# A change to a kernel

A Trainium2 kernel in raw Bass. Each change is traced through the code before it is run; then its result is given, and at the end why.

## The inputs

From the reference program:

~~~python
D_MODEL = 1024
BATCH = 1
SEQ = 512
DEPTH = 2
N_MIXERS = 3
D_FF = 2816
LN_EPS = 1e-5
ALPHA = (2 * DEPTH) ** 0.25
BETA = (8 * DEPTH) ** -0.25
GRID_W = 64
NA_HEADS = 16
NA_HEAD_DIM = D_MODEL // NA_HEADS
NA_ROWS = 8
NA_COLS = 16
NA_QB = 16
HGRN_HEAD_DIM = 128
HGRN_HEADS = D_MODEL // HGRN_HEAD_DIM
HGRN_CHUNK = 64
S5_GROUP_CH = 16
S5_STATE = 64
S5_GROUPS = D_MODEL // S5_GROUP_CH
S5_GROUP_BLOCK = 16
N_NA_LAYERS = (DEPTH + N_MIXERS - 1) // N_MIXERS
N_HGRN_LAYERS = (DEPTH + N_MIXERS - 2) // N_MIXERS
N_S5_LAYERS = (DEPTH + N_MIXERS - 3) // N_MIXERS
kernel_name = 'hybrid_na_hgrn2_s5_macaron_deepnorm_encoder'
_drawn_inputs = setup_inputs
def setup_inputs(seed: int = 0) -> dict:
    key = jax.random.key(seed)
    ks = jax.random.split(key, 24)
    d = D_MODEL
    def nrm(k, shape, s):
        return jax.random.normal(k, shape, jnp.float32) * s
    s5_shape = (N_S5_LAYERS, 2, S5_GROUPS, S5_STATE)
    n_idx = jnp.arange(S5_STATE, dtype=jnp.float32)
    return {
        'x': nrm(ks[0], (BATCH, SEQ, d), 1.0),
        'c': nrm(ks[1], (BATCH, d), 1.0),
        'ada_w': nrm(ks[2], (DEPTH, d, 9 * d), d ** -0.5),
        'ada_b': nrm(ks[3], (DEPTH, 9 * d), 0.01),
        'ln_g': 1.0 + nrm(ks[4], (DEPTH, 3, d), 0.01),
        'ln_b': nrm(ks[5], (DEPTH, 3, d), 0.01),
        'ffn_w_in': nrm(ks[6], (DEPTH, 2, d, 2 * D_FF), d ** -0.5),
        'ffn_w_out': nrm(ks[7], (DEPTH, 2, D_FF, d), BETA * D_FF ** -0.5),
        'na_w_qkv': nrm(ks[8], (N_NA_LAYERS, d, 3 * d), d ** -0.5),
        'na_rpb': nrm(ks[9], (N_NA_LAYERS, NA_HEADS, 2 * NA_ROWS - 1, 2 * NA_COLS - 1), 0.1),
        'na_w_out': nrm(ks[10], (N_NA_LAYERS, d, d), BETA * d ** -0.5),
        'hgrn_w_in': nrm(ks[11], (N_HGRN_LAYERS, d, 5 * d), d ** -0.5),
        'hgrn_lb_logits': nrm(ks[12], (2, DEPTH, d), 0.1),
        'hgrn_norm_g': 1.0 + nrm(ks[13], (N_HGRN_LAYERS, d), 0.01),
        'hgrn_w_out': nrm(ks[14], (N_HGRN_LAYERS, d, d), BETA * d ** -0.5),
        's5_a_re': -0.5 + nrm(ks[15], s5_shape, 0.01),
        's5_a_im': math.pi * n_idx + nrm(ks[16], s5_shape, 0.01),
        's5_log_dt': jax.random.uniform(ks[17], (N_S5_LAYERS, 2, S5_GROUPS), jnp.float32, math.log(1e-3), math.log(1e-1)),
        's5_b_re': nrm(ks[18], (N_S5_LAYERS, S5_GROUPS, S5_STATE, S5_GROUP_CH), (2 * S5_GROUP_CH) ** -0.5),
        's5_b_im': nrm(ks[19], (N_S5_LAYERS, S5_GROUPS, S5_STATE, S5_GROUP_CH), (2 * S5_GROUP_CH) ** -0.5),
        's5_c_re': nrm(ks[20], (N_S5_LAYERS, S5_GROUPS, S5_GROUP_CH, S5_STATE), S5_STATE ** -0.5),
        's5_c_im': nrm(ks[21], (N_S5_LAYERS, S5_GROUPS, S5_GROUP_CH, S5_STATE), S5_STATE ** -0.5),
        's5_d': nrm(ks[22], (N_S5_LAYERS, d), 1.0),
        's5_w_out': nrm(ks[23], (N_S5_LAYERS, d, 2 * d), BETA * d ** -0.5),
    }
def setup_inputs(seed=0):
    import zlib
    import numpy as np
    out = dict(_drawn_inputs(seed))
    spreads = {}
    factors = {'ada_b': 7.337, 'na_rpb': 8.0, 'hgrn_lb_logits': 8.0, 'hgrn_norm_g': 8.0}
    for name, (base, spread) in spreads.items():
        noise = np.random.default_rng([zlib.crc32(name.encode()), seed]).standard_normal(out[name].shape)
        drawn = base * np.exp(spread * noise) if base else spread * noise
        out[name] = jnp.asarray(drawn.astype(out[name].dtype))
    for name, factor in factors.items():
        out[name] = (out[name] * factor).astype(out[name].dtype)
    return out
~~~

## The kernel

This version passes the check below. Parts that the changes do not touch are left out, as marked.

~~~python
from contextlib import ExitStack
import concourse.bass as bass
from concourse import mybir
class Phase:
    def __init__(self, kind, iters, body, kt, ffn=None, layer=None, sub=None, half=None, tile0=0, mixer=None, last=False,
                 per_tile=1, ln=None):
        self.kind, self.iters, self.body, self.kt = kind, iters, body, kt
        self.ffn, self.layer, self.sub, self.half, self.tile0 = ffn, layer, sub, half, tile0
        self.mixer, self.last, self.per_tile, self.ln = mixer, last, per_tile, ln
        self.ada = None
class AdaRide:
    def __init__(self, n, ride0, layer, half0, start=0):
        self.n, self.ride0, self.layer, self.half0, self.start = n, ride0, layer, half0, start
P = 128
# ... lines 15 to 21 left out
T = 512
D = 1024
KT = D // P
F = 2816
FT = F // P
LAYERS = 2
MODS = 9
EPS = 1e-5
ALPHA = (2 * LAYERS) ** 0.25
GRID = 64
ROWS = T // GRID
NA_HEADS = 16
# ... lines 34 to 41 left out
RPB_R, RPB_C = 15, 31
TAB_C = 64
# ... lines 44 to 46 left out
HG_BANK = [0, 1, 2, 0, 1]
MIX_OUT_BANK = [[0, 1, 2, 4], [5, 0, 1, 2]]
CH = 64
NCH = T // CH
HALF_PAIRS = [12, 10]
NLN = 6
PIPELINED = ("na", "hg")
# ... lines 54 to 59 stand in the diff
        self.w_lo_done = sem("w_lo_done")
        self.unit_done = sem("unit_done")
        self.pair_free = sem("pair_free")
        self.silu_done = sem("silu_done")
        self.g32_done = sem("g32_done")
# ... lines 65 to 81 left out
        self.cent_done = sem("cent_done")
        self.pool_cent_done = sem("pool_cent_done")
        self.norm_done = sem("norm_done")
        self.h_hi_done = sem("h_hi_done")
        self.h32_done = sem("h32_done")
# ... lines 87 to 92 stand in the diff
        self.silu_c = sem("silu_c")
        self.lb_act = sem("lb_act")
        self.cols = sem("cols")
        self.x_loaded = sem("x_loaded")
        self.xt_mm = sem("xt_mm")
        self.xt_done = sem("xt_done")
        self.ada_step = sem("ada_step")
        self.acc_out_ready = sem("acc_out_ready")
        self.ada_reduced = sem("ada_reduced")
        self.mods_taken = sem("mods_taken")
        self.fin_done = sem("fin_done")
        self.fin_mm = sem("fin_mm")
# ... lines 105 to 107 left out
        self.tab_zero = sem("tab_zero")
        self.tab_init = sem("tab_init")
        self.tab_in = sem("tab_in")
# ... lines 111 to 159 left out
        self.hrstd_done = sem("hrstd_done")
        self.n1_done = sem("n1_done")
        self.n2_done = sem("n2_done")
        self.hhi_done = sem("hhi_done")
        self.ho_ready = sem("ho_ready")
# ... lines 165 to 171 stand in the diff
    phases = []
    def add(**k):
        phases.append(Phase(**k))
    for ffn in range(4):
        layer, sub = ffn // 2, ffn % 2
        for half, pairs in enumerate(HALF_PAIRS):
            add(kind="in", ffn=ffn, layer=layer, sub=sub, half=half, iters=pairs // 2, body=4, kt=KT, tile0=half * HALF_PAIRS[0])
            add(kind="out", ffn=ffn, layer=layer, sub=sub, half=half, iters=KT // 2, body=4, kt=pairs // 2, tile0=half * HALF_PAIRS[0],
                last=half == 1, per_tile=2, ln=[0, 2, 3, 5][ffn])
# ... lines 181 to 186 left out
    half, ride = [4, 0], 0
    for m, (n, layer, start) in enumerate(((0, 0, 0), (1, 0, 0), (2, 0, 1), (6, 1, 0), (7, 1, 0), (8, 1, 0), (11, 1, 1))):
        phases[n].ada = AdaRide(m, ride - start, layer, half[layer] - start, start)
# ... lines 190 to 194 left out
    for n, ph in enumerate(phases):
        ph.n = n
        ph.u0, ph.p0, ph.y0, ph.t0 = unit, pair, otile, stat
        ph.uses, ph.last_user = list(uses), list(last_user)
# ... lines 199 to 210 left out
def build(nc, x_in, c_in, ada_w, ada_b, ln_g, ln_b, ffn_w_in, ffn_w_out, na_w_qkv, na_rpb, na_w_out,
          hgrn_w_in, hgrn_lb_logits, hgrn_norm_g, hgrn_w_out, out):
    phases = plan_phases()
    ctx = ExitStack()
    with ctx:
        def sb(name, shape, dt=F32, where=ctx):
            return where.enter_context(nc.sbuf_tensor(name, shape, dt))
        sb("lead", [P, 96])
        x = sb("x", [P, KT, T])
        h_hi = sb("h_hi", [P, KT, T], F32R)
        h_lo = sb("h_lo", [P, KT, T], F32R)
        raw = [sb(f"raw{s}", [P, KT, P]) for s in range(4)]
        w_hi = [sb(f"w_hi{s}", [P, KT, P], F32R) for s in range(4)]
        w_lo = [sb(f"w_lo{s}", [P, KT, P], F32R) for s in range(4)]
        zt = [sb(f"zt{i}", [P, T]) for i in range(2)]
        sq = sb("sq", [P, T])
        zsum = sb("zsum", [P, T])
# ... lines 228 to 231 left out
        ident = sb("ident", [P, P])
        mean_w = sb("mean_w", [P, P])
        head_w = sb("head_w", [P, P])
        one = sb("one", [P, 1])
        warm = sb("warm", [P, 1])
        eps_col = sb("eps_col", [P, 1])
        vec = sb("vec", [P, 3, P])
        c_silu = sb("c_silu", [P, KT])
        mods = sb("mods", [P, LAYERS, MODS, KT])
        A = sb("A", [P, NLN, KT])
        B = sb("B", [P, NLN, KT])
        M = sb("M", [P, NLN, KT])
        AG = sb("AG", [P, NLN, KT])
        AB = sb("AB", [P, NLN, KT])
        lb = sb("lb", [P, 2, KT])
        lb1 = sb("lb1", [P, 2, KT])
        small = sb("small", [P, 4, 2 * KT])
        sb("gap", [P, 112])
# ... lines 250 to 256 stand in the diff
            g_hi = sb("g_hi", [P, HALF_PAIRS[0], T], F32R, where=reg)
            g_lo = sb("g_lo", [P, HALF_PAIRS[0], T], F32R, where=reg)
# ... lines 259 to 266 stand in the diff
            ona_lo = sb("ona_lo", [P, KT, T], F32R, where=reg)
            q_sb = sb("q_sb", [P, GRID, ROWS], where=reg)
            k_sb = sb("k_sb", [P, ROWS, GRID], where=reg)
            v_win = sb("v_win", [P, CB, ROWS, KW], where=reg)
            v_key = sb("v_key", [P, CB * 2, P], where=reg)
            tab = [sb(f"tab{i}", [P, ROWS, TAB_C], where=reg) for i in range(2)]
# ... lines 273 to 281 left out
        reg = ExitStack()
# ... lines 283 to 315 left out
        table = nc.dram_tensor("bias_rows", [NA_HEADS, RPB_R + 1, TAB_C], F32)
        ps = ctx.enter_context(nc.psum_tensor("ps", [P, 8, 512], F32))
        S = Semaphores(lambda name: ctx.enter_context(nc.semaphore(name)))
# ... lines 319 to 325 left out
        ada = ada_w.rearrange("l (k p) n -> l k p n", p=P)
        def unit_of(ph, i, s):
            return ph.u0 + ph.body * i + s
        def source(ph, i, s):
            if ph.kind == "in":
                col = (ph.tile0 + s // 2) * P + (F if s % 2 else 0)
# ... lines 332 to 349 left out
        def drive(eng, convert, finish, end, after, ride=None):
            for n, ph in enumerate(phases):
                def steps(i):
# ... lines 353 to 382 left out
        def g_base(ph):
            return phases[ph.n - 1].p0
        @block.sync
        def _(sp):
            def load(ph, i, s):
                slot_free(sp, S.w_lo_done, ph, i, s)
                if ph.kind == "hg" and s == 4 and isinstance(i, int):
                    sp.wait_ge(S.unit_done, ph.u0)
                sp.dma_start(raw[s][:, 0:ph.kt, :], source(ph, i, s)).then_inc(S.w_loaded[s], 16)
            def ada_loads(ph, i, s):
# ... lines 393 to 401 stand in the diff
                for hp in range(2):
                    if not isinstance(i, int):
                        sp.wait_ge(S.bias_done, i * 2 + hp - 1)
# ... lines 405 to 440 stand in the diff
                    for s in range(ph.body):
                        load(ph, i, s)
                        if ph.ada is not None:
                            ada_loads(ph, i, s)
                    if ph.kind == "na":
                        tab_loads(i)
                nxt = phases[n + 1] if n + 1 < len(phases) else None
                for s in range(4):
                    if nxt is not None and s < nxt.body:
                        load(nxt, 0, s)
                    if nxt is not None and nxt.ada is not None and nxt.ada.start == 0:
# ... lines 452 to 454 left out
            for t in range(T // P):
                sp.wait_ge(S.fin_left, t + 1)
                sp.wait_ge(S.fin_right, t + 1)
                sp.dma_start(out[0, t * P:(t + 1) * P, :], x_tok[:, t, :]).then_inc(S.out_done, 16)
            sp.wait_ge(S.out_done, 16 * (T // P))
        @block.scalar
        def _(act):
            def convert(ph, i, s):
                act.wait_ge(S.w_loaded[s], lot(ph, i, s))
                slot_free(act, S.unit_done, ph, i, s)
                nc.scalar.activation(w_hi[s][:, 0:ph.kt, :], raw[s][:, 0:ph.kt, :], ACT.Copy).then_inc(S.w_hi_done, 1)
            def finish(ph, i, s):
                if ph.kind == "in" and s % 2 == 1:
                    pair = ph.p0 + s // 2 + i * 2
                    act.wait_ge(S.unit_done, unit_of(ph, i, s) + 1)
                    act.wait_ge(S.pair_free, pair + 1)
# ... lines 471 to 479 left out
                if ph.kind == "na":
                    if s == 0:
                        act.wait_ge(S.unit_done, unit_of(ph, i, s) + 1)
# ... lines 483 to 503 left out
            def hgrn_step(ph, i, s):
                later = not (isinstance(i, int) and i == 0)
                bank = ps[:, HG_BANK[s], :]
# ... lines 507 to 558 left out
            def hgrn_keys(j, d):
                act.wait_ge(S.kkt_mm, j * 2 + d + 1)
                nc.scalar.activation(kk_tok[d][:], ps[:, 3, :], ACT.Copy).then_inc(S.kkt_ready, 1)
# ... lines 562 to 564 left out
            def root(j, heads_gated):
# ... lines 566 to 569 left out
                nc.scalar.activation(q_sig[:], q_sig[:], ACT.Exp, scale=-0.5).then_inc(S.hrstd_done, 1)
# ... lines 571 to 576 left out
            def keys_turned(j):
# ... lines 578 to 580 left out
                nc.scalar.activation(v_key[:], ps[:, 5:7, :], ACT.Copy).then_inc(S.vkey_ready, 1)
            def second_turned(j):
                act.wait_ge(S.pt_mm, j * 2 + 2)
                nc.scalar.activation(p_key[1][:], ps[:, 5:7, :], ACT.Copy).then_inc(S.pt_ready1, 1)
            def end(ph, i):
                if ph.kind == "na" and isinstance(i, int) and i == ph.iters - 1:
                    keys_turned(i)
                    second_turned(i)
                if ph.kind == "hg" and isinstance(i, int) and i == ph.iters - 1:
                    for d in range(2):
# ... lines 591 to 598 stand in the diff
                    if n * KT + k >= 2:
                        act.wait_ge(S.h_ready, n * KT + k - 1)
                    nc.scalar.activation(h32[k % 2][:], x[:, k, :], ACT.Identity, bias=B[:, n, k:k + 1],
                                         scale=A[:, n, k:k + 1]).then_inc(S.h32_done, 1)
            def after(ph, nxt):
                if ph.kind != "out" or not ph.last:
                    return
                n = ph.ln
                if nxt is not None and nxt.body > 3:
                    convert(nxt, 0, 3)
# ... lines 609 to 611 left out
                nc.scalar.activation(mean[:], ps[:, 6, :], ACT.Copy).then_inc(S.mean_copied, 1)
                if n < NLN - 1:
                    make_h(n + 1)
                else:
                    for k in range(KT):
                        act.wait_ge(S.norm_done, (n + 1) * KT + k + 1)
                        nc.scalar.activation(x[:, k, :], x[:, k, :], ACT.Identity, bias=AB[:, n, k:k + 1],
                                             scale=AG[:, n, k:k + 1]).then_inc(S.fin_done, 1)
# ... lines 620 to 636 stand in the diff
            count = {"cols": 0}
            def col(ins):
                count["cols"] += 1
                ins.then_inc(S.cols, 1)
                dve.wait_ge(S.cols, count["cols"])
            def convert(ph, i, s):
                dve.wait_ge(S.w_hi_done, unit_of(ph, i, s) + 1)
                nc.vector.tensor_tensor(w_lo[s][:, 0:ph.kt, :], raw[s][:, 0:ph.kt, :], w_hi[s][:, 0:ph.kt, :].bitcast(F32),
                                        ALU.subtract).then_inc(S.w_lo_done, 1)
            def finish(ph, i, s):
                if ph.kind == "in" and s % 2 == 1:
# ... lines 648 to 650 left out
                    nc.vector.tensor_tensor(g32[par][:], s_tmp[par][:], ps[:, s, :], ALU.mult).then_inc(S.pair_free, 1)
                    dve.wait_ge(S.pair_free, pair + 3)
                    nc.vector.tensor_scalar(g_hi[:, bass.ds(i * 2 + par, 1)], g32[par][:], 1.0, None, ALU.mult).then_inc(S.g_hi_done, 1)
                    dve.wait_ge(S.g_hi_done, pair + 1)
                    nc.vector.tensor_tensor(g_lo[:, bass.ds(i * 2 + par, 1)], g32[par][:],
                                            g_hi[:, bass.ds(i * 2 + par, 1)].bitcast(F32), ALU.subtract).then_inc(S.g_ready, 1)
                if ph.kind == "out" and s % ph.per_tile == ph.per_tile - 1:
                    j = s // ph.per_tile
                    tile = i * (ph.body // ph.per_tile) + j
                    dve.wait_ge(S.unit_done, unit_of(ph, i, s) + 1)
                    m = M[:, ph.ln, :]
                    bank = MIX_OUT_BANK[i][s] if ph.mixer is not None else 4 + j % 2
                    xo = x[:, bass.ds(tile, 1)]
                    if not ph.last:
                        if ph.ln > 0:
                            dve.wait_ge(S.x_ready, KT * ph.ln)
                        nc.vector.scalar_tensor_tensor(out=xo, in0=ps[:, bank, :], scalar=m[:, bass.ds(tile, 1)], in1=xo,
                                                       op0=ALU.mult, op1=ALU.add).then_inc(S.y_read, 1)
                    else:
# ... lines 670 to 674 left out
                        nc.vector.scalar_tensor_tensor(out=zt[j % 2][:], in0=ps[:, bank, :], scalar=m[:, bass.ds(tile, 1)],
                                                       in1=xo, op0=ALU.mult, op1=ALU.add).then_inc(S.y_read, 1)
                        dve.wait_ge(S.y_read, tile + ph.y0 + 3)
                        nc.vector.tensor_scalar(xo, zt[j % 2][:], 1.0, None, ALU.mult).then_inc(S.x_copied, 1)
# ... lines 679 to 790 left out
            def decay(i, d):
# ... lines 792 to 800 left out
                last = (CH - 1) * (1 - d)
                nc.vector.tensor_tensor(lg[d][:].rearrange("p (c t) -> p c t", t=CH), b,
                                        b[:, :, ref:ref + 1].to_broadcast([P, NCH, CH]), ALU.subtract).then_inc(S.dd_done, 1)
# ... lines 804 to 811 left out
                nc.vector.tensor_tensor(g, end_, mine, ALU.subtract).then_inc(S.gs1_done, 1)
# ... lines 813 to 824 left out
            def states(j, d):
# ... lines 826 to 829 left out
                for m, ch in enumerate(order[:-1]):
# ... lines 831 to 833 left out
                    else:
                        dve.wait_ge(S.st_done, n * (NCH - 1) + m)
                        nc.vector.scalar_tensor_tensor(out=st[d][:, m], in0=st[d][:, m - 1], scalar=gam[d][:, ch:ch + 1],
                                                       in1=new, op0=ALU.mult, op1=ALU.add).then_inc(S.st_done, 1)
            def normed(j):
                dve.wait_ge(S.hrstd_done, j + 1)
                nc.vector.tensor_tensor(on[:], ps[:, 7, :], q_sig[:], ALU.mult).then_inc(S.n1_done, 1)
                dve.wait_ge(S.n1_done, j + 1)
                dve.wait_ge(S.gs_done, j + 1)
                nc.vector.scalar_tensor_tensor(out=on[:], in0=on[:], scalar=vec[:, 2, bass.ds(j, 1)], in1=gt[:],
                                               op0=ALU.mult, op1=ALU.mult).then_inc(S.n2_done, 1)
                dve.wait_ge(S.n2_done, j + 1)
                nc.vector.tensor_scalar(ohg_hi[:, bass.ds(j, 1)], on[:], 1.0, None, ALU.mult).then_inc(S.hhi_done, 1)
# ... lines 847 to 889 stand in the diff
                sc = mods[:, layer, 3 * sub + 1]
                sh = mods[:, layer, 3 * sub]
                t = small[:, 2, 0:KT]
                col(nc.vector.tensor_scalar(t, sc, 1.0, None, ALU.add))
                col(nc.vector.tensor_tensor(A[:, n], g, t, ALU.mult))
                col(nc.vector.tensor_tensor(t, b, t, ALU.mult))
                col(nc.vector.tensor_tensor(B[:, n], t, sh, ALU.add))
            def scale(n, layer, sub):
                col(nc.vector.tensor_scalar(M[:, n], mods[:, layer, 3 * sub + 2], 1.0 if sub == 1 else 0.5, None, ALU.mult))
            def low_parts(n, k):
                dve.wait_ge(S.h32_done, n * KT + k + 1)
                nc.vector.tensor_tensor(h_lo[:, k, :], h32[k % 2][:], h_hi[:, k, :].bitcast(F32), ALU.subtract).then_inc(S.h_ready, 1)
            def after(ph, nxt):
# ... lines 903 to 923 left out
                def centre(k):
                    nc.vector.tensor_tensor(x[:, k, :], x[:, k, :], ps[:, 6, :], ALU.subtract).then_inc(S.cent_done, 1)
                def normalise(k):
# ... lines 927 to 930 left out
                    nc.vector.tensor_tensor(x[:, k, :], x[:, k, :], ps[:, 7, :], ALU.mult).then_inc(S.norm_done, 1)
# ... lines 932 to 935 left out
                nc.vector.tensor_tensor(tok[:, 1], tok[:, 0], tok[:, 0], ALU.mult).then_inc(S.tok_done, 1)
                dve.wait_ge(S.tok_done, 2 * n + 1)
                dve.wait_ge(S.stat_done, 2 * n + 2)
                nc.vector.scalar_tensor_tensor(out=tok[:, 2], in0=ps[:, 7, 0:blocks], scalar=EPS, in1=tok[:, 1],
                                               op0=ALU.add, op1=ALU.subtract).then_inc(S.tok_done, 1)
# ... lines 941 to 955 left out
                for k in range(2, KT):
                    normalise(k)
                    if n < NLN - 1:
                        low_parts(n + 1, k - 2)
                if n < NLN - 1:
                    low_parts(n + 1, KT - 2)
                    low_parts(n + 1, KT - 1)
                else:
                    for t in range(T // P):
                        dve.wait_ge(S.fin_mm, 2 * t + 2)
                        nc.vector.tensor_copy(x_tok[:, t, D // 2:D], ps[:, 2 * t + 1, :]).then_inc(S.fin_right, 1)
            nc.vector.memset(one[:], 1.0).then_inc(S.const_done, 1)
            nc.vector.memset(eps_col[:], EPS).then_inc(S.const_done, 1)
# ... lines 969 to 977 stand in the diff
                l1 = vec[:, 2, 16 + dr * 16:24 + dr * 16]
# ... lines 979 to 1012 stand in the diff
        @block.gpsimd
        def _(pool):
            nc.gpsimd.memset(ident[:], 0.0).then_inc(S.hconst, 1)
            pool.wait_ge(S.hconst, 1)
            nc.gpsimd.affine_select(out=ident[:], in_=ident[:], compare_op=ALU.not_equal, fill=1.0, base=0,
                                    pattern=[[-1, P]], channel_multiplier=1).then_inc(S.const_done, 1)
            nc.gpsimd.memset(zsum[:], 0.0).then_inc(S.tab_zero, 1)
            def restart_sums(n):
# ... lines 1021 to 1024 left out
                else:
                    pool.wait_ge(S.tab_init, 16)
                nc.gpsimd.memset(zsum[:], 0.0).then_inc(S.zeroed, 1)
                nc.gpsimd.memset(qsum[:], 0.0).then_inc(S.zeroed, 1)
                pool.wait_ge(S.zeroed, 2 * (n + 1))
            def next_residual(n):
                for k in range(KT):
                    pool.wait_ge(S.h32_done, (n + 1) * KT + k + 1)
                    nc.gpsimd.tensor_scalar(x[:, k, :], x[:, k, :], AG[:, n, k:k + 1], AB[:, n, k:k + 1],
                                            ALU.mult, ALU.add).then_inc(S.x_ready, 1)
            def centre(n):
                pool.wait_ge(S.x_copied, KT * (n + 1))
                pool.wait_ge(S.mean_copied, n + 1)
                for k in range(DVE_CENTRED, KT):
                    nc.gpsimd.tensor_tensor(x[:, k, :], x[:, k, :], mean[:], ALU.subtract).then_inc(S.pool_cent_done, 1)
            def add_up(ph, i, j, tiles):
# ... lines 1041 to 1043 left out
                nc.gpsimd.tensor_tensor(zsum[:], zsum[:], zt[j % 2][:], ALU.add).then_inc(S.zsum_done, 1)
            def make_bias(i):
                for hp in range(2):
# ... lines 1047 to 1050 left out
                    for v in range(3):
                        ins = nc.gpsimd.tensor_tensor(bias[hp][:, v].rearrange("p (a b) -> p a b", b=KW),
# ... lines 1053 to 1146 left out
        def _(pe):
# ... lines 1148 to 1159 left out
            def first_units(ph, banks, n, free=None):
# ... lines 1161 to 1171 left out
                for s, bank in enumerate(banks):
# ... lines 1173 to 1176 left out
                    ins.then_inc(S.unit_done, 1)
            def out_part(ph, s, ks, bank_free=None):
                hi, lo, ready = (ona_hi, ona_lo, S.o_ready) if ph.mixer == "na" else (ohg_hi, ohg_lo, S.ho_ready)
                bank = MIX_OUT_BANK[0][s]
                if ks[0] == 0:
                    pe.wait_ge(S.w_lo_done, ph.u0 + s + 1)
# ... lines 1183 to 1188 left out
                if ks[-1] == KT - 1:
                    ins.then_inc(S.unit_done, 1)
# ... lines 1191 to 1205 left out
            def keep_busy(ph, times):
                moving = ona_hi if ph.mixer == "na" else ohg_hi if ph.mixer == "hg" else g_hi
                for _ in range(times):
                    nc.tensor.matmul(ps[:, 3, :], w_hi[0][:, 0, :], moving[:, 0, :], start=True, stop=True)
            def statistics(ph):
# ... lines 1211 to 1214 left out
                pe.wait_ge(S.sq_done, (n + 1) * KT)
                token_sums(7, sq, False).then_inc(S.stat_done, 1)
                pe.wait_ge(S.mean_taken, n + 1)
                spread(6, 0).then_inc(S.mean_spread, 1)
                keep_busy(ph, 1)
# ... lines 1220 to 1233 stand in the diff
                    at = (i + ph.ada.half0) * HT + ph.ada.layer * MODS * KT + k
                    ins = nc.tensor.matmul(ps[:, 7, bass.ds(at, 1)], acc_out[:, k * P:(k + 1) * P], one[:], start=True, stop=True)
                ins.then_inc(S.ada_reduced, 1)
            def keys(j):
                pe.wait_ge(S.v_ready, j + 1)
                if not (isinstance(j, int) and j == 0):
                    pe.wait_ge(S.pt_ready1, j)
                for w in range(CB * 2):
                    src = v_win[:, w // 2].rearrange("p a b -> p (a b)")[:, (w % 2) * P:(w % 2 + 1) * P]
                    ins = nc.tensor.transpose(ps[:, 5 + w // 4, (w % 4) * P:(w % 4 + 1) * P], src, ident[:])
# ... lines 1244 to 1301 left out
            def hgrn(j, part):
                first = isinstance(j, int) and j == 0
                if part in (0, 1):
# ... lines 1305 to 1311 left out
                    for part_of, keys_of in ((1 - d, kk[d]), (d, kk_early[d])):
                        for b in range(T // P):
                            two = slice(b * P // CH, (b + 1) * P // CH)
# ... lines 1315 to 1340 left out
                if part == 3:
                    if not first:
                        pe.wait_ge(S.n1_done, j)
                    for d in range(2):
                        n = j * 2 + d
                        pe.wait_ge(S.am_ready, n + 1)
                        for b in range(T // P):
                            c = slice(b * P, (b + 1) * P)
                            nc.tensor.matmul(ps[:, 7, c], v_tok[:, c], am[d][:, c], start=d == 0 and b == 0, stop=False,
                                             skip_group_check=True)
                    for d in range(2):
# ... lines 1352 to 1354 left out
                        for m, ch in enumerate(order[1:]):
                            pe.wait_ge(S.st_done, n * (NCH - 1) + m + 1)
                            ins = nc.tensor.matmul(ps[:, 7, ch * CH:(ch + 1) * CH], st[d][:, m], qg[d][:, ch * CH:(ch + 1) * CH],
                                                   start=False, stop=d == 1 and m == NCH - 2, skip_group_check=True)
                        ins.then_inc(S.inter_mm, 1)
                if part == 4:
# ... lines 1361 to 1384 stand in the diff
                                if s % 2 == 0:
                                    pe.wait_ge(S.pair_free, i * 2 + (ph.p0 + s // 2 + 1))
                                unit(ph, i, s, s, h_hi, h_lo, None, True, True)
                        if ph.ada is not None and not (isinstance(i, int) and i < ph.ada.start):
# ... lines 1389 to 1418 left out
                if ph.kind == "na":
# ... lines 1420 to 1438 left out
                    last, nxt = ph.iters - 1, phases[ph.n + 1]
# ... lines 1440 to 1451 left out
                if ph.kind == "hg":
# ... lines 1453 to 1474 left out
                    last, nxt = ph.iters - 1, phases[ph.n + 1]
# ... lines 1476 to 1517 left out
~~~

## The check

Each version is built for the chip and then run in the instruction-level simulator with its race detector on. The run must end, and the outputs must be finite and agree with the reference within bounds. A version can fail by a data race, a semaphore race, a deadlock, NaN or inf, wrong values, a read of memory that it has not written, or a refusal by the build. The simulator fills memory that was never written with NaN and refuses most reads of bytes that still belong to an earlier tile.

## Change 1, to the kernel above

~~~diff
--- before.py
+++ after.py
@@ -54,6 +54,12 @@
 DVE_CENTRED = 4
 HM = D // 2
 HT = HM // P
+BOOT_Q = 4
+BOOT_COLS = D // BOOT_Q
+BOOT_KT = BOOT_COLS // P
+BOOT_DVE = 6
+BOOT_STEPS = BOOT_Q * (BOOT_DVE - 1)
+X_BANK = [4, 5, 3]
 class Semaphores:
     def __init__(self, sem):
         self.w_hi_done = sem("w_hi_done")
@@ -87,6 +93,7 @@
         self.h_ready = sem("h_ready")
         self.x_ready = sem("x_ready")
         self.const_done = sem("const_done")
+        self.c_in = sem("c_in")
         self.small_in = sem("small_in")
         self.vec_mm = sem("vec_mm")
         self.vec_done = sem("vec_done")
@@ -165,7 +172,7 @@
         self.hconst = sem("hconst")
         self.am_zero = sem("am_zero")
         self.w_loaded = [sem(f"w_loaded{s}") for s in range(5)]
-        self.boot_loaded = [sem(f"boot_loaded{s}") for s in range(7)]
+        self.boot_loaded = [sem(f"boot_loaded{s}") for s in range(8)]
         self.ada_loaded = [sem(f"ada_loaded{s}") for s in range(4)]
         self.tab_loaded = [sem(f"tab_loaded{s}") for s in range(2)]
 def plan_phases():
@@ -250,7 +257,7 @@
         reg = ExitStack()
         with reg:
             x_tok = sb("x_tok", [P, T // P, D], where=reg)
-            boot = [sb(f"boot{i}", [P, D], where=reg) for i in range(7)]
+            boot = [sb(f"boot{i}", [P, 2, 2, BOOT_COLS], where=reg) for i in range(8)]
             vrow = sb("vrow", [P, 3, P], where=reg)
         reg = ExitStack()
         with reg:
@@ -259,8 +266,8 @@
             s_tmp = [sb(f"s_tmp{i}", [P, T], where=reg) for i in range(2)]
             g32 = [sb(f"g32_{i}", [P, T], where=reg) for i in range(2)]
             ada_raw = [sb(f"ada_raw{i}", [P, 2, HM], where=reg) for i in range(4)]
-            acc = sb("acc", [P, D], where=reg)
-            acc_out = sb("acc_out", [P, D], where=reg)
+            acc = sb("acc", [P, HM], where=reg)
+            acc_out = sb("acc_out", [P, HM], where=reg)
         reg = ExitStack()
         with reg:
             ona_hi = sb("ona_hi", [P, KT, T], F32R, where=reg)
@@ -393,9 +400,9 @@
                 ride = i + ph.ada.ride0
                 if not (isinstance(ride, int) and ride == 0):
                     if s == 3:
-                        sp.wait_ge(S.acc_out_ready, ride + 2)
+                        sp.wait_ge(S.acc_out_ready, ride + BOOT_Q)
                     else:
-                        sp.wait_ge(S.ada_step, (ride + 1) * (KT - 1) + 2 * s + 2)
+                        sp.wait_ge(S.ada_step, (ride - 1) * (KT - 1) + (BOOT_STEPS + 2 * s + 2))
                 sp.dma_start(ada_raw[s][:], ada[ph.ada.layer, 2 * s:2 * s + 2, :, bass.ds((i + ph.ada.half0) * HM, HM)].rearrange("k p n -> p k n")
                              ).then_inc(S.ada_loaded[s], 16)
             def tab_loads(i):
@@ -405,36 +412,47 @@
                     sp.dma_start(tab[hp][:].rearrange("p a b -> p (a b)"),
                                  bass.AP(tensor=table, offset=i * (2 * (RPB_R + 1) * TAB_C) + hp * (RPB_R + 1) * TAB_C,
                                          ap=[[1, QB], [TAB_C, ROWS], [1, ROWS * TAB_C]])).then_inc(S.tab_loaded[hp], 16)
+            def boot_load(q, j):
+                if q >= 2 and j == 0:
+                    sp.wait_ge(S.ada_reduced, q - 1)
+                b = (4 * q + j) % 8
+                for row in range(2):
+                    src = ada[0, 2 * j + row, :, 0:2 * D].rearrange("p (m q c) -> p m q c", m=2, q=BOOT_Q)
+                    sp.dma_start(boot[b][:, row], src[:, :, q, :]).then_inc(S.boot_loaded[b], 16)
+            def x_load(h):
+                c = slice(h * HM, (h + 1) * HM)
+                sp.dma_start(x_tok[:, :, c], x_in[0, :, c].rearrange("(t p) d -> p t d", p=P)).then_inc(S.x_loaded, 16)
+            sp.dma_start(vrow[40:48, 2, :], c_in.rearrange("b (r p) -> (b r) p", p=P)).then_inc(S.c_in, 16)
+            sp.dma_start(vrow[0:8, 2, :], hgrn_norm_g.rearrange("l (r p) -> (l r) p", p=P)).then_inc(S.c_in, 16)
+            sp.dma_start(vrow[8:40, 2, :], hgrn_lb_logits.rearrange("a l (r p) -> (a l r) p", p=P)).then_inc(S.c_in, 16)
+            for j in range(3):
+                boot_load(0, j)
             sp.dma_start(vrow[0:72, 0, :], ada_b[0].rearrange("(r p) -> r p", p=P)).then_inc(S.small_in, 16)
             sp.dma_start(vrow[0:72, 1, :], ada_b[1].rearrange("(r p) -> r p", p=P)).then_inc(S.small_in, 16)
             sp.dma_start(vrow[72:120, 0, :], ln_g.rearrange("l s (r p) -> (l s r) p", p=P)).then_inc(S.small_in, 16)
             sp.dma_start(vrow[72:120, 1, :], ln_b.rearrange("l s (r p) -> (l s r) p", p=P)).then_inc(S.small_in, 16)
-            sp.dma_start(vrow[0:8, 2, :], hgrn_norm_g.rearrange("l (r p) -> (l r) p", p=P)).then_inc(S.small_in, 16)
-            sp.dma_start(vrow[8:40, 2, :], hgrn_lb_logits.rearrange("a l (r p) -> (a l r) p", p=P)).then_inc(S.small_in, 16)
-            sp.dma_start(vrow[40:48, 2, :], c_in.rearrange("b (r p) -> (b r) p", p=P)).then_inc(S.small_in, 16)
-            for k in range(2 * KT):
-                if k == 14:
-                    sp.wait_ge(S.acc_out_ready, 1)
-                elif k >= 7:
-                    sp.wait_ge(S.ada_step, k - 6 - k // 15)
-                two = ada[0, k % KT, :, 0:2 * D].rearrange("p (m h c) -> p m h c", m=2, h=2)
-                sp.dma_start(boot[k % 7][:].rearrange("p (m c) -> p m c", m=2), two[:, :, k // KT, :]).then_inc(S.boot_loaded[k % 7], 16)
-                if k == 3:
-                    for t in range(T // P):
-                        sp.dma_start(x_tok[:, t, :], x_in[0, t * P:(t + 1) * P, :]).then_inc(S.x_loaded, 16)
-                if k == 11:
-                    load(phases[0], 0, 0)
-            for s in range(1, 4):
-                load(phases[0], 0, s)
+            boot_load(0, 3)
+            x_load(0)
+            load(phases[0], 0, 0)
+            load(phases[0], 0, 1)
+            for j in range(4):
+                boot_load(1, j)
+            load(phases[0], 0, 2)
+            x_load(1)
+            sp.wait_ge(S.tab_zero, 1)
+            sp.dma_start(table[:].rearrange("h r c -> (h r) c").rearrange("(a b) c -> a (b c)", b=2), zsum[:, 0:2 * TAB_C]).then_inc(S.tab_init, 16)
+            for j in range(4):
+                boot_load(2, j)
+            load(phases[0], 0, 3)
+            for j in range(4):
+                boot_load(3, j)
+            sp.wait_ge(S.tab_init, 16)
+            sp.dma_start(table[:, 0:RPB_R, 16:16 + RPB_C], na_rpb[0]).then_inc(S.tab_in, 16)
             for s in range(4):
                 ada_loads(phases[0], 0, s)
-            sp.wait_ge(S.tab_zero, 1)
-            sp.dma_start(table[:].rearrange("h r c -> (h r) c").rearrange("(a b) c -> a (b c)", b=2), zsum[:, 0:2 * TAB_C]).then_inc(S.tab_init, 16)
-            sp.wait_ge(S.tab_init, 16)
-            sp.dma_start(table[:, 0:RPB_R, 16:16 + RPB_C], na_rpb[0]).then_inc(S.tab_in, 16)
-            sp.wait_ge(S.tab_in, 16)
             for n, ph in enumerate(phases):
                 if ph.kind == "na":
+                    sp.wait_ge(S.tab_in, 16)
                     sp.wait_ge(S.unit_done, ph.u0)
                     tab_loads(0)
                 with sp.Fori(1, ph.iters) as i:
@@ -591,8 +609,8 @@
                         hgrn_keys(i, d)
                     square(i)
                     root(i, ph.iters)
-            def make_h(n):
-                for k in range(KT):
+            def make_h(n, ks=range(KT)):
+                for k in ks:
                     act.wait_ge(S.norm_done, n * KT + k + 1)
                     nc.scalar.activation(h_hi[:, k, :], x[:, k, :], ACT.Identity, bias=B[:, n, k:k + 1],
                                          scale=A[:, n, k:k + 1]).then_inc(S.h_hi_done, 1)
@@ -620,17 +638,31 @@
                     for t in range(T // P):
                         act.wait_ge(S.fin_mm, 2 * t + 1)
                         nc.scalar.activation(x_tok[:, t, 0:D // 2], ps[:, 2 * t, :], ACT.Copy).then_inc(S.fin_left, 1)
+            def x_across(k):
+                act.wait_ge(S.xt_mm, k + 1)
+                nc.scalar.activation(x[:, k, :], ps[:, X_BANK[k % 3], :], ACT.Copy, scale=ALPHA).then_inc(S.xt_done, 1)
+            def boot_h(q):
+                act.wait_ge(S.xt_done, BOOT_KT * (q + 1))
+                make_h(0, range(BOOT_KT * q, BOOT_KT * (q + 1)))
             act.wait_ge(S.vec_done, 1)
             nc.scalar.activation(c_silu[:], ps[:, 6, 2 * P + 40:2 * P + 48], ACT.Silu).then_inc(S.silu_c, 1)
-            for k in range(KT):
-                act.wait_ge(S.xt_mm, k + 1)
-                nc.scalar.activation(x[:, k, :], ps[:, k % 6, :], ACT.Copy, scale=ALPHA).then_inc(S.xt_done, 1)
             act.wait_ge(S.lb_act, 1)
             nc.scalar.activation(small[:, 0], small[:, 0], ACT.Exp)
             nc.scalar.activation(small[:, 1], small[:, 1], ACT.Exp).then_inc(S.lb_act, 1)
-            for s in range(4):
-                convert(phases[0], 0, s)
-            make_h(0)
+            x_across(0)
+            x_across(1)
+            convert(phases[0], 0, 0)
+            boot_h(0)
+            x_across(2)
+            x_across(3)
+            convert(phases[0], 0, 1)
+            boot_h(1)
+            convert(phases[0], 0, 2)
+            for k in range(4, KT):
+                x_across(k)
+            boot_h(2)
+            convert(phases[0], 0, 3)
+            boot_h(3)
             drive(act, convert, finish, end, after)
         @block.vector
         def _(dve):
@@ -847,43 +879,48 @@
                 dve.wait_ge(S.hhi_done, j + 1)
                 nc.vector.tensor_tensor(ohg_lo[:, bass.ds(j, 1)], on[:], ohg_hi[:, bass.ds(j, 1)].bitcast(F32),
                                         ALU.subtract).then_inc(S.ho_ready, 1)
-            def ada_steps(slot, k, w, width, arrived):
+            def ada_steps(slot, steps, k, w, row, last, arrived):
                 dve.wait_ge(*arrived)
                 if k == 0:
                     if not (isinstance(slot, int) and slot == 0):
                         dve.wait_ge(S.acc_out_ready, slot)
-                    nc.vector.tensor_scalar(acc[:, 0:width], w, c_silu[:, 0:1], None, ALU.mult).then_inc(S.ada_step, 1)
+                    nc.vector.tensor_scalar(acc[:], w, c_silu[:, row:row + 1], None, ALU.mult).then_inc(S.ada_step, 1)
                     return
-                dve.wait_ge(S.ada_step, slot * (KT - 1) + k)
-                if k < KT - 1:
-                    nc.vector.scalar_tensor_tensor(out=acc[:, 0:width], in0=w, scalar=c_silu[:, k:k + 1], in1=acc[:, 0:width],
+                dve.wait_ge(S.ada_step, steps + k)
+                if k < last:
+                    nc.vector.scalar_tensor_tensor(out=acc[:], in0=w, scalar=c_silu[:, row:row + 1], in1=acc[:],
                                                    op0=ALU.mult, op1=ALU.add).then_inc(S.ada_step, 1)
                     return
                 if not (isinstance(slot, int) and slot == 0):
                     dve.wait_ge(S.ada_reduced, slot)
-                nc.vector.scalar_tensor_tensor(out=acc_out[:, 0:width], in0=w, scalar=c_silu[:, k:k + 1], in1=acc[:, 0:width],
+                nc.vector.scalar_tensor_tensor(out=acc_out[:], in0=w, scalar=c_silu[:, row:row + 1], in1=acc[:],
                                                op0=ALU.mult, op1=ALU.add).then_inc(S.acc_out_ready, 1)
             def ride_ada(ph, i, s):
                 ride = i + ph.ada.ride0
                 for k in (2 * s, 2 * s + 1):
-                    ada_steps(ride + 2, k, ada_raw[s][:, k % 2, :], HM, (S.ada_loaded[s], ride * 16 + 16))
+                    ada_steps(ride + BOOT_Q, ride * (KT - 1) + BOOT_STEPS, k, ada_raw[s][:, k % 2, :], k, KT - 1,
+                              (S.ada_loaded[s], ride * 16 + 16))
+            def boot_steps(q):
+                for k in range(BOOT_DVE):
+                    b = (4 * q + k // 2) % 8
+                    ada_steps(q, q * (BOOT_DVE - 1), k, boot[b][:, k % 2].rearrange("p m c -> p (m c)"), k, BOOT_DVE - 1,
+                              (S.boot_loaded[b], 32 * (q // 2 + 1)))
             def take_mods(ph):
                 rows = range(ph.ada.start, ph.iters)
                 layer, h0 = ph.ada.layer, ph.ada.half0 + ph.ada.start
                 c0, c1 = h0 * HT, (h0 + len(rows)) * HT
-                dve.wait_ge(S.ada_reduced, ph.ada.ride0 + ph.iters + 2)
+                dve.wait_ge(S.ada_reduced, ph.ada.ride0 + ph.iters + BOOT_Q)
                 nc.vector.tensor_tensor(mods[:, layer].rearrange("p a b -> p (a b)")[:, c0:c1],
                                         ps[:, 7, layer * MODS * KT + c0:layer * MODS * KT + c1], vec[:, layer, c0:c1],
                                         ALU.add).then_inc(S.mods_taken, 1)
                 dve.wait_ge(S.mods_taken, ph.ada.n + 1)
-            def boot_columns(h):
-                c = slice(h * HT, (h + 1) * HT)
-                dve.wait_ge(S.ada_reduced, h + 1)
+            def boot_columns(q):
+                c = slice(q * BOOT_KT, (q + 1) * BOOT_KT)
+                dve.wait_ge(S.ada_reduced, q + 1)
                 col(nc.vector.tensor_tensor(mods[:, 0, 0:2, c], ps[:, 7, 0:2 * KT].rearrange("p (m k) -> p m k", k=KT)[:, :, c],
                                             vec[:, 0, 0:2 * KT].rearrange("p (m k) -> p m k", k=KT)[:, :, c], ALU.add))
                 col(nc.vector.tensor_scalar(A[:, 0, c], mods[:, 0, 1, c], 1.0, 1.0 / ALPHA, ALU.add, ALU.mult))
-                dve.wait_ge(S.xt_done, KT)
-                nc.vector.tensor_copy(B[:, 0, c], mods[:, 0, 0, c]).then_inc(S.norm_done, HT)
+                nc.vector.tensor_copy(B[:, 0, c], mods[:, 0, 0, c]).then_inc(S.norm_done, BOOT_KT)
             def columns(n, layer, sub):
                 g = vec[:, 0, 72 + (n - 1) * KT:72 + n * KT]
                 b = vec[:, 1, 72 + (n - 1) * KT:72 + n * KT]
@@ -969,9 +1006,7 @@
             nc.vector.memset(mean_w[:], 1.0 / D).then_inc(S.pair_free, 2)
             nc.vector.memset(head_w[:], 1.0 / P).then_inc(S.y_read, 2)
             dve.wait_ge(S.vec_mm, 1)
-            for t, cols in enumerate((120, 120, 48)):
-                ins = nc.vector.tensor_copy(vec[:, t, 0:cols], ps[:, 6, t * P:t * P + cols])
-            ins.then_inc(S.vec_done, 1)
+            nc.vector.tensor_copy(vec[:, 2, 0:48], ps[:, 6, 2 * P:2 * P + 48]).then_inc(S.vec_done, 1)
             dve.wait_ge(S.vec_done, 1)
             for dr in range(2):
                 l0 = vec[:, 2, 8 + dr * 16:16 + dr * 16]
@@ -979,34 +1014,45 @@
                 mx = small[:, 2, 0:KT]
                 col(nc.vector.tensor_tensor(mx, l0, l1, ALU.max))
                 col(nc.vector.tensor_tensor(small[:, 0, dr * KT:(dr + 1) * KT], l0, mx, ALU.subtract))
-                col(nc.vector.tensor_tensor(small[:, 1, dr * KT:(dr + 1) * KT], l1, mx, ALU.subtract))
-            nc.vector.tensor_scalar(AG[:], vec[:, 0, 72:120].rearrange("p (a b) -> p a b", b=KT), ALPHA, None, ALU.mult).then_inc(S.lb_act, 1)
-            col(nc.vector.tensor_scalar(AB[:], vec[:, 1, 72:120].rearrange("p (a b) -> p a b", b=KT), ALPHA, None, ALU.mult))
-            col(nc.vector.tensor_copy(AG[:, NLN - 1], vec[:, 0, 112:120]))
-            col(nc.vector.tensor_copy(AB[:, NLN - 1], vec[:, 1, 112:120]))
+                lb_in = nc.vector.tensor_tensor(small[:, 1, dr * KT:(dr + 1) * KT], l1, mx, ALU.subtract)
+                if dr == 0:
+                    col(lb_in)
+            lb_in.then_inc(S.lb_act, 1)
             dve.wait_ge(S.silu_c, 1)
-            def boot_step(g):
-                ada_steps(g // KT, g % KT, boot[g % 7][:], D, (S.boot_loaded[g % 7], 16 * (g // 7 + 1)))
-            for g in range(KT):
-                boot_step(g)
+            boot_steps(0)
+            dve.wait_ge(S.vec_mm, 2)
+            for t in range(2):
+                ins = nc.vector.tensor_copy(vec[:, t, 0:120], ps[:, 6, t * P:t * P + 120])
+            ins.then_inc(S.vec_done, 1)
+            dve.wait_ge(S.vec_done, 2)
+            boot_columns(0)
             dve.wait_ge(S.lb_act, 2)
             col(nc.vector.tensor_tensor(small[:, 2], small[:, 0], small[:, 1], ALU.add))
             col(nc.vector.reciprocal(small[:, 3], small[:, 2]))
             col(nc.vector.tensor_tensor(lb[:].rearrange("p a b -> p (a b)"), small[:, 1], small[:, 3], ALU.mult))
             col(nc.vector.tensor_scalar(lb1[:], lb[:], -1.0, 1.0, ALU.mult, ALU.add))
-            boot_step(KT)
-            boot_step(KT + 1)
-            boot_columns(0)
-            for g in range(2, KT):
-                boot_step(KT + g)
-                if g in (4, 5, 6):
-                    low_parts(0, g - 4)
             convert(phases[0], 0, 0)
+            low_parts(0, 0)
+            low_parts(0, 1)
+            convert(phases[0], 0, 1)
+            boot_steps(1)
             boot_columns(1)
-            for k in range(3, KT):
-                low_parts(0, k)
-                if k in (4, 5, 6):
-                    convert(phases[0], 0, k - 3)
+            low_parts(0, 2)
+            low_parts(0, 3)
+            convert(phases[0], 0, 2)
+            col(nc.vector.tensor_scalar(AG[:], vec[:, 0, 72:120].rearrange("p (a b) -> p a b", b=KT), ALPHA, None, ALU.mult))
+            col(nc.vector.tensor_scalar(AB[:], vec[:, 1, 72:120].rearrange("p (a b) -> p a b", b=KT), ALPHA, None, ALU.mult))
+            col(nc.vector.tensor_copy(AG[:, NLN - 1], vec[:, 0, 112:120]))
+            col(nc.vector.tensor_copy(AB[:, NLN - 1], vec[:, 1, 112:120]))
+            boot_steps(2)
+            boot_columns(2)
+            low_parts(0, 4)
+            low_parts(0, 5)
+            convert(phases[0], 0, 3)
+            boot_steps(3)
+            boot_columns(3)
+            low_parts(0, 6)
+            low_parts(0, 7)
             for s in range(4):
                 ride_ada(phases[0], 0, s)
             drive(dve, convert, finish, end, after, ride_ada)
@@ -1220,14 +1266,45 @@
                 pe.wait_ge(S.rstd_done, n + 1)
                 spread(7, 3).then_inc(S.rstd_spread, 1)
                 keep_busy(ph, 9)
-            def reduce_boot(h):
-                pe.wait_ge(S.acc_out_ready, h + 1)
-                for k in range(KT):
-                    at = (k // HT) * KT + h * HT + k % HT
-                    ins = nc.tensor.matmul(ps[:, 7, at:at + 1], acc_out[:, k * P:(k + 1) * P], one[:], start=True, stop=True)
+            def reduce_boot(q):
+                pe.wait_ge(S.acc_out_ready, q + 1)
+                column = lambda k: (k // BOOT_KT) * KT + q * BOOT_KT + k % BOOT_KT
+                for k in range(2 * BOOT_KT):
+                    nc.tensor.matmul(ps[:, 7, column(k):column(k) + 1], acc_out[:, k * P:(k + 1) * P], one[:], start=k == 0, stop=False,
+                                     skip_group_check=True)
+                b = (4 * q + BOOT_DVE // 2) % 8
+                pe.wait_ge(S.boot_loaded[b], 32 * (q // 2 + 1))
+                for row in range(BOOT_DVE, KT):
+                    for k in range(2 * BOOT_KT):
+                        w = boot[b][:, row - BOOT_DVE, k // BOOT_KT, (k % BOOT_KT) * P:(k % BOOT_KT + 1) * P]
+                        last = row == KT - 1 and k == 2 * BOOT_KT - 1
+                        ins = nc.tensor.matmul(ps[:, 7, column(k):column(k) + 1], w, c_silu[:, row:row + 1], start=False, stop=last,
+                                               skip_group_check=True)
                 ins.then_inc(S.ada_reduced, 1)
+            def x_turned(h):
+                pe.wait_ge(S.x_loaded, 16 * (h + 1))
+                for k in range(h * HT, (h + 1) * HT):
+                    if k >= 3:
+                        pe.wait_ge(S.xt_done, k - 2)
+                    for t in range(T // P):
+                        ins = nc.tensor.transpose(ps[:, X_BANK[k % 3], t * P:(t + 1) * P], x_tok[:, t, k * P:(k + 1) * P], ident[:])
+                    ins.then_inc(S.xt_mm, 1)
+            def boot_unit(s, ks):
+                pe.wait_ge(S.w_lo_done, s + 1)
+                for k in ks:
+                    pe.wait_ge(S.h_hi_done, k + 1)
+                    nc.tensor.matmul(ps[:, s, :], w_hi[s][:, k, :], h_hi[:, k, :], start=k == 0, stop=False)
+                    nc.tensor.matmul(ps[:, s, :], w_lo[s][:, k, :], h_hi[:, k, :], start=False, stop=False)
+                for k in ks:
+                    pe.wait_ge(S.h_ready, k + 1)
+                    ins = nc.tensor.matmul(ps[:, s, :], w_hi[s][:, k, :], h_lo[:, k, :], start=False, stop=k == KT - 1)
+                if ks[-1] == KT - 1:
+                    ins.then_inc(S.unit_done, 1)
+            def boot_busy(bank, times):
+                for _ in range(times):
+                    nc.tensor.matmul(ps[:, bank, :], w_hi[0][:, 0, :], h_hi[:, 0, :], start=True, stop=True)
             def reduce_ada(ph, i):
-                pe.wait_ge(S.acc_out_ready, i + ph.ada.ride0 + 3)
+                pe.wait_ge(S.acc_out_ready, i + ph.ada.ride0 + BOOT_Q + 1)
                 if ph.ada.n > 0:
                     pe.wait_ge(S.mods_taken, ph.ada.n)
                 for k in range(HT):
@@ -1361,24 +1438,41 @@
                     pe.wait_ge(S.osq_done, j + 1)
                     nc.tensor.matmul(ps[:, 3, :], head_w[:], osq[:], start=True, stop=True).then_inc(S.ms_mm, 1)
             pe.wait_ge(S.const_done, 3)
-            pe.wait_ge(S.small_in, 16 * 7)
-            for t, rows in enumerate((120, 120, 48)):
-                ins = nc.tensor.transpose(ps[:, 6, t * P:t * P + rows], vrow[0:rows, t, :], ident[0:rows, 0:rows])
+            pe.wait_ge(S.c_in, 16 * 3)
+            nc.tensor.transpose(ps[:, 6, 2 * P:2 * P + 48], vrow[0:48, 2, :], ident[0:48, 0:48]).then_inc(S.vec_mm, 1)
+            pe.wait_ge(S.silu_c, 1)
+            pe.wait_ge(S.small_in, 16 * 4)
+            for t in range(2):
+                ins = nc.tensor.transpose(ps[:, 6, t * P:t * P + 120], vrow[0:120, t, :], ident[0:120, 0:120])
             ins.then_inc(S.vec_mm, 1)
-            pe.wait_ge(S.x_loaded, 16 * (T // P))
-            for k in range(KT):
-                if k >= 6:
-                    pe.wait_ge(S.xt_done, k - 5)
-                for t in range(T // P):
-                    ins = nc.tensor.transpose(ps[:, k % 6, t * P:(t + 1) * P], x_tok[:, t, k * P:(k + 1) * P], ident[:])
-                ins.then_inc(S.xt_mm, 1)
             reduce_boot(0)
+            x_turned(0)
+            boot_unit(0, range(0, 2))
+            boot_unit(1, range(0, 2))
+            pe.wait_ge(S.vec_done, 2)
+            boot_busy(6, 6)
             reduce_boot(1)
+            boot_busy(6, 6)
+            boot_unit(0, range(2, 4))
+            boot_unit(1, range(2, 4))
+            x_turned(1)
+            boot_unit(2, range(0, 4))
+            reduce_boot(2)
+            boot_busy(6, 10)
+            for s in range(3):
+                boot_unit(s, range(4, 6))
+            reduce_boot(3)
+            pe.wait_ge(S.xt_done, KT)
+            boot_unit(3, range(0, 6))
+            for s in range(4):
+                boot_unit(s, range(6, 8))
             h_uses = 0
             for ph in phases:
                 if ph.kind == "in":
                     def units(i):
-                        if ph.half == 0 and isinstance(i, int):
+                        if ph.half == 0 and isinstance(i, int) and ph.n == 0:
+                            pe.wait_ge(S.pair_free, 2)
+                        elif ph.half == 0 and isinstance(i, int):
                             first_units(ph, range(4), ph_h(ph), ph.p0)
                         else:
                             for s in range(4):
~~~

### Trace

1. Diff in order.
- Constants: BOOT_Q=4, BOOT_COLS=256, BOOT_KT=2, BOOT_DVE=6, BOOT_STEPS=20, X_BANK=[4,5,3].
- Semaphores: `c_in` is new and `boot_loaded` grows to 8.
- SBUF: `boot` becomes eight [P,2,2,256] tiles; `acc` and `acc_out` shrink to 512 columns.
- Sync: ride thresholds change; `boot_load` and `x_load` are new; prologue loads are reordered; the `tab_in` wait moves into the "na" branch.
- Scalar: `make_h` takes a range; `x_across` and `boot_h` are interleaved with converts.
- Vector: `ada_steps` is generalised; `boot_steps`, quartered `boot_columns`, a split `vec` copy, a moved `lb_act` increment, later AG/AB.
- Tensor: `reduce_boot` also contracts rows 6 and 7; `x_turned`, `boot_unit`, `boot_busy` are new; phase 0 trip 0 waits on `pair_free` in place of `first_units`.

2. Layout. The boot region holds x_tok 0–16384, boot 16384–49152, vrow 49152–50688. The FFN region, at the same base, holds g_hi and g_lo 0–49152, s_tmp from 49152, g32 from 53248, ada_raw 57344–73728, then acc and acc_out. Do acc or ada_raw hit live boot bytes? No, both lie past 50688. vrow now lies under s_tmp[0], but phase 0's activations there follow `unit_done`, and the tensor engine reads vrow before any unit. g_hi and g_lo are written only after units that come behind `reduce_boot(3)`.

3. Accumulation counts. Each boot slot gives five `ada_step` (k=0..4) and one `acc_out_ready` (k=5). Slot 3, k=4 waits 15+4=19, which is right. Ride r starts at 20+7r. The reload for s=1, r=1 waits 0+20+4=24, after that ride's k=3. For s=3 it waits r+4, which is the previous ride's output. `reduce_ada` at ride 0 waits 5, and `take_mods` adds 4. These agree.

4. Boot buffers. b=(4q+j)%8, so q=2 reuses 0–3. It waits `ada_reduced` >= 1, and `reduce_boot(0)` follows both the vector steps and the direct reads of boot[3]. q=3 waits 2. Each buffer receives two DMAs of 16 and its readers wait 32 or 64, the full total, with the second pair issued only after the first wait was passed. No partial count is consumed here.

5. Bank 7. Could `start=k == 0` lose earlier quarters? The Trainium skill's PSUM page says that the first matmul clears bits over the bank and not data. Columns k=1..3 then find clear bits and overwrite, rows 6 and 7 add, and earlier quarters' data stays. Could `reduce_boot(1)` write bank 7 while `boot_columns(0)` reads it? It waits `acc_out_ready` >= 2, which the vector engine issues after boot_columns(0), whose `col` waits for its read. Quarter 3 against ride 0 is held the same way by `acc_out_ready` >= 5.

6. Bank 6. The c transpose gives vec_mm 1, the copy gives vec_done 1, and Silu reads the bank. The tensor engine waits `silu_c` before the next transposes; `boot_busy(6, 6)` waits `vec_done` >= 2. The vector engine waits vec_mm 2, then reads vec[:,0] after vec_done 2. Ordered.

7. Banks 3, 4, 5. `x_turned(0)` writes 4,5,3, and k=3 waits xt_done 1. k=7 waits 5. Unit 3 takes bank 3 after `xt_done` >= KT. No conflict.

8. Deadlock trial. Scalar: x 0, x 1, convert 0, boot_h(0), x 2, x 3, convert 1. Tensor runs all of x_turned(0) before boot_unit(0), so xt_mm reaches 4 once xt_done is 1. Vector: boot_columns(0) gives norm_done 2, then convert 0, low parts 0 and 1, convert 1, boot_steps(1), whose last step needs ada_reduced 1, already given. Middle: boot_h(1) needs norm_done 4; low parts 2 and 3 follow. x 4 follows convert 2 and needs only xt_mm 5. Last: boot_steps(3) waits ada_reduced 3, after boot_unit(1, 2..4) and reduce_boot(2), both satisfiable. No cycle shows.

9. Removed `xt_done` wait in boot_columns: does make_h read x early? `boot_h(q)` waits `BOOT_KT * (q + 1)`, which covers exactly tiles 2q and 2q+1. `lb_act`: the last of the four inputs increments it, and the earlier three are waited through `col`. Closed.

10. x loading. `x_load(h)` does `.then_inc(S.x_loaded, 16)` for columns 0–511 or 512–1023. `x_turned` waits `pe.wait_ge(S.x_loaded, 16 * (h + 1))`: 16 for h=0, 32 for h=1. The old code waited once, for the total of 64. Is the second DMA held until the first wait has passed? Between `x_load(0)` and `x_load(1)` sync issues load 0, load 1, `boot_load(1, j)` and load 2. boot_load waits only for `q >= 2`. Each load is the first use of its own raw slot in phase 0; `slot_free`'s body is left out, but a first use has no predecessor to wait for, and no printed line ties it to `xt_mm`. So both halves can be in flight on one semaphore.

11. Can the count 16 be mixed? The skill's DMA page says that a DMA adds to its semaphore from up to 16 engines finishing independently, that completion is not FIFO per issuing engine, and that a threshold for DMA k can be met by early increments of DMA k+1 sharing the semaphore. With twelve engines of half 0 and four of half 1 finished, x_loaded is 16 and the h=0 transposes may read x_tok rows not landed. Queue order does not close it, and neither do the transfers issued between. The h=1 wait for 32 is a total and sound.

12. Other shared DMA counts: c_in waits 48 of 48 and small_in 64 of 64; tab_init and tab_in have one DMA each. Only x_loaded has a partial threshold with a later DMA unheld.

13. Weighing: arithmetic, banks, layout and progress close. The open fault is `x_loaded` >= 16, which increments of either half can meet; it exists on every schedule where sync runs ahead, since nothing holds it. The forecast is a semaphore race reported at that wait, with stale x_tok reads as its possible consequence.

Verdict before the run: it fails with a semaphore race (chance of passing: 14 in 100).

### Result

The version failed with a semaphore race.

~~~text
SemaphoreRace: PE (I-7135) waits for semaphore $138 x_loaded >= 16, which can be met by SP (I-67) (incremented it to 16) and also by SP (I-79) (incremented it to 32): on hardware the wait may pass after either.
~~~

## Trying a fix

Steps 10 and 11 found it: SP (I-67) is `x_load(0)` and SP (I-79) is `x_load(1)`, both on semaphore $138, and PE (I-7135) is the 16 wait in `x_turned(0)`. To keep the early start of `x_turned(0)`, the repair must keep half 1's increments out of that wait; one semaphore per half does so without holding back a transfer.

~~~diff
--- before.py
+++ after.py
@@ -101,5 +101,5 @@
         self.lb_act = sem("lb_act")
         self.cols = sem("cols")
-        self.x_loaded = sem("x_loaded")
+        self.x_loaded = [sem(f"x_loaded{s}") for s in range(2)]
         self.xt_mm = sem("xt_mm")
         self.xt_done = sem("xt_done")
@@ -422,5 +422,5 @@
             def x_load(h):
                 c = slice(h * HM, (h + 1) * HM)
-                sp.dma_start(x_tok[:, :, c], x_in[0, :, c].rearrange("(t p) d -> p t d", p=P)).then_inc(S.x_loaded, 16)
+                sp.dma_start(x_tok[:, :, c], x_in[0, :, c].rearrange("(t p) d -> p t d", p=P)).then_inc(S.x_loaded[h], 16)
             sp.dma_start(vrow[40:48, 2, :], c_in.rearrange("b (r p) -> (b r) p", p=P)).then_inc(S.c_in, 16)
             sp.dma_start(vrow[0:8, 2, :], hgrn_norm_g.rearrange("l (r p) -> (l r) p", p=P)).then_inc(S.c_in, 16)
@@ -1283,5 +1283,5 @@
                 ins.then_inc(S.ada_reduced, 1)
             def x_turned(h):
-                pe.wait_ge(S.x_loaded, 16 * (h + 1))
+                pe.wait_ge(S.x_loaded[h], 16)
                 for k in range(h * HT, (h + 1) * HT):
                     if k >= 3:
~~~

Each half now raises its own semaphore once, and its wait asks for the whole 16, so no other transfer can meet it. The patch adds one semaphore; $138 for `x_loaded` and the printed list after it suggest a total below 256. A use of `x_loaded` in a left-out line would break, which is unlikely. The main risk is another fault of the large reordering that the first message hid; the traced banks, buffers and counts close. Chance of passing: 79 in 100.

The patched version passed the check.

The run confirms that the 16 wait on each entry of `x_loaded` satisfies the check, and that the semaphore total builds. It proves no left-out line beyond what the check exercises, and the patched version was not run on a chip. The patch cures the fault: each wait is now the full count of one transfer. It keeps both halves in flight and the early start of `x_turned(0)`, and gives up one semaphore.

## Why change 1 failed

The deciding rule is on the Trainium skill's DMA page: the up to 16 engines of a transfer finish independently, so increments of a later DMA can fill an earlier threshold. Before the change four x loads shared one semaphore, but its only wait, `16 * (T // P)` = 64, was the full total. On the chip, by that page, the transposes of half 0 could read columns of `x_tok` that have not landed, so harm is possible (not run).

The trace in hindsight. Steps 10 and 11 decided it: 16 for the first half, 32 in total, and nothing that holds the second DMA. Step 3 is false in "after that ride's k=3" if the ride meant is r=1: the threshold 24 is reached by ride 0's k=3 (20+4), while ride 1's own k=3 gives 31. The conclusion there stands. Step 12's "Only x_loaded has a partial threshold" rests in part on left-out lines, since `slot_free` and `lot` guard `w_loaded`. Step 10 marked its own reliance on `slot_free`; the message settles that doubt. The pass of the patched version supports the closures on banks, layout and progress, in the simulator only.

To carry over. When a load is split so that a consumer can start on the first part, check whether its wait is still the full total of its semaphore; if it is a partial count, look for an order that puts the later DMA on that semaphore after the wait, or after the completion of the DMAs that the wait counts.
